# A change to a kernel

A Trainium2 kernel in raw Bass. Each change is traced through the code before it is run; then its result is given, and at the end why.

## The inputs

From the reference program:

~~~python
D_MODEL = 4096
BATCH = 1
SEQ = 256
DEPTH = 1
MLA_HEADS = 16
Q_LORA_RANK = 1024
KV_LORA_RANK = 512
QK_NOPE_DIM = 128
QK_ROPE_DIM = 64
QK_HEAD_DIM = QK_NOPE_DIM + QK_ROPE_DIM
V_HEAD_DIM = 128
MLA_WIDTH = MLA_HEADS * V_HEAD_DIM
ROPE_THETA = 10000.0
Q_BLOCK = 128
DIL_GROUPS = ((128, 1), (512, 4), (2048, 16))
N_DIL_GROUPS = 3
DSWA_HEADS_PER_GROUP = 8
DSWA_HEADS = N_DIL_GROUPS * DSWA_HEADS_PER_GROUP
DSWA_HEAD_DIM = 128
DSWA_QKV_WIDTH = DSWA_HEADS * DSWA_HEAD_DIM
DSWA_WIDTH = DSWA_HEADS_PER_GROUP * DSWA_HEAD_DIM
REL_BUCKETS = 32
REL_MAX_DISTANCE = 1024
DEEPNORM_ALPHA = (2.0 * DEPTH) ** 0.25
DEEPNORM_BETA = (8.0 * DEPTH) ** -0.25
LN_EPS = 1e-5
RMS_EPS = 1e-6
NEG_INF = -1e30
IN_SPLITS = (
    Q_LORA_RANK,
    KV_LORA_RANK + QK_ROPE_DIM,
    DSWA_QKV_WIDTH,
    DSWA_QKV_WIDTH,
    DSWA_QKV_WIDTH,
    MLA_WIDTH,
    DSWA_WIDTH,
    D_MODEL,
    D_MODEL,
)
IN_WIDTH = sum(IN_SPLITS)
DSWA_V_START = IN_OFFSETS[3]
~~~

The reference program's inputs, by name, type and shape:

~~~text
x: float32 [1, 256, 4096]
emb_ln_g: float32 [4096]
emb_ln_b: float32 [4096]
rel_bias: float32 [32, 24]
w_in: float32 [1, 4096, 22080]
q_a_norm_g: float32 [1, 1024]
w_q_b: float32 [1, 1024, 3072]
kv_a_norm_g: float32 [1, 512]
w_kv_b: float32 [1, 512, 4096]
w_o_mla: float32 [1, 2048, 4096]
w_o_dswa: float32 [1, 1024, 4096]
w_out: float32 [1, 4096, 4096]
ln_g: float32 [1, 4096]
ln_b: float32 [1, 4096]
~~~

## The kernel

This version passes the check below. Parts that the changes do not touch are left out, as marked.

~~~python
import numpy as np
from contextlib import ExitStack, contextmanager
import concourse.bass as bass
from concourse import mybir
F32 = mybir.dt.float32
F32R = mybir.dt.float32r
ALU = mybir.AluOpType
ACT = mybir.ActivationFunctionType
AX = mybir.AxisListType
P = 128
D = 4096
SEQ = 256
TT = SEQ // P
Q_RANK, KV_RANK = 1024, 512
MLA_HEADS, NOPE, ROPE, HD = 16, 128, 64, 128
QHD = NOPE + ROPE
MLA_W = MLA_HEADS * HD
GROUPS = ((128, 1), (512, 4), (2048, 16))
NG, GH = len(GROUPS), 8
DS_W = GH * HD
QKV_W = NG * DS_W
BUCKETS, MAX_DIST = 32, 1024
ALPHA = 2.0 ** 0.25
LN_EPS, RMS_EPS, NEG = 1e-5, 1e-6, -1e30
MLA_SCALE, DS_SCALE = QHD ** -0.5, HD ** -0.5
COL_QA = 0
COL_KVA = COL_QA + Q_RANK
COL_DQ = COL_KVA + KV_RANK + ROPE
COL_DK = COL_DQ + QKV_W
COL_DV = COL_DK + QKV_W
COL_GM = COL_DV + QKV_W
COL_GD = COL_GM + MLA_W
COL_RM = COL_GD + DS_W
COL_RD = COL_RM + D
RES, LEN = TT, P
NDR, NDL = 2 * RES - 1, 2 * LEN - 1
ROWLEN = NDR * NDL
PITCH = 768
CW = 512
RING = 4
XPARTS = D // CW
AHEAD = 3
Z_CUTS = (0, 2, 4, 8, 16, 24, 32)
WARM = 3
KT = D // P
QUAD = CW // HD
UNIT_Q = 2 * QHD
KV_PAIRS, OTHER_PAIRS, GATE_PAIRS = 6, 2, 7
PAIRS = KV_PAIRS + OTHER_PAIRS + GATE_PAIRS
QUADS = KT // 2
BLOCK_COLS = [COL_DK + CW * n for n in range(2 * KV_PAIRS)] + [COL_GM + CW, COL_GM + 2 * CW, COL_GM + 3 * CW, COL_RD + 7 * CW] \
    + [COL_RM + CW + CW * n for n in range(2 * GATE_PAIRS)]
K_BLOCK, V_BLOCK, GM_BLOCK = 0, KV_PAIRS, 2 * KV_PAIRS
RM_BLOCK = GM_BLOCK + 2 * OTHER_PAIRS
RD_BLOCKS = [RM_BLOCK + GATE_PAIRS + n for n in range(GATE_PAIRS)] + [GM_BLOCK + 3]
SEVEN = tuple(range(2, QUADS - 1, 2))
NQ = PAIRS * QUADS
RAWS, HIS = 4, 3
def is_seven(g):
    return g % QUADS in SEVEN
def hi_buffer(g):
    return 0 if g == 0 else (g + 1) % HIS
def sevens_before(g):
    return sum(is_seven(n) for n in range(g))
def splits_before(g):
    return g + sevens_before(g)
def pair_loads(p):
    return [(0, 2, BLOCK_COLS[2 * p])] if BLOCK_COLS[2 * p + 1] == BLOCK_COLS[2 * p] + CW else \
        [(i, 1, BLOCK_COLS[2 * p + i]) for i in range(2)]
def quad_arrivals(g):
    return 16 * sum(len(pair_loads(n // QUADS)) for n in range(g % RAWS, g + 1, RAWS))
def gated_pieces(p):
    if p < KV_PAIRS + OTHER_PAIRS - 1:
        return ()
    return (1, 2) if p == KV_PAIRS + OTHER_PAIRS - 1 else (1, 2, 4)
def gated_before(p):
    return sum(len(gated_pieces(n)) for n in range(p))
def positions():
    t, p = np.meshgrid(np.arange(TT), np.arange(P), indexing="ij")
    return TT * p + t
def rope_table():
    inv = np.float32(1.0) / (np.float32(10000.0) ** (np.arange(0, ROPE, 2, dtype=np.float32) / np.float32(ROPE)))
    ang = (positions().astype(np.float32)[:, :, None] * inv[None, None, :].astype(np.float32)).astype(np.float32)
    cos, sin = np.cos(ang.astype(np.float64)), np.sin(ang.astype(np.float64))
    both = np.stack([np.concatenate([cos, cos], -1), np.concatenate([-sin, sin], -1)], 0)
    return np.ascontiguousarray(both.transpose(2, 0, 1, 3).astype(np.float32))
def bucket_table():
# ... lines 88 to 95 left out
    table[b, np.arange(rel.size)] = 1.0
    for g, (window, dil) in enumerate(GROUPS):
        ok = (n % dil == 0) & (n <= window // 2)
        table[BUCKETS + g] = np.where(ok, 0.0, NEG)
    return np.ascontiguousarray(table[:, ::-1])
class Chunk:
    def __init__(self, w, col, per, left, slots, kt, width, side):
        self.w, self.col, self.per, self.left = w, col, per, left
        self.slots, self.kt, self.width, self.side = slots, kt, width, side
class Section:
    def __init__(self, name, turns, chunks):
        self.name, self.turns, self.chunks = name, turns, chunks
        self.per_slot, self.per_chunk = sum(c.slots for c in chunks), len(chunks)
def sections():
    def full(col, per, side, w="in"):
        return Chunk(w, col, per, "h", KT // 2, 2, CW, side)
    def unit(u, per, side):
        return [Chunk("qb", UNIT_Q * u, per * UNIT_Q, "qa", 4, 2, UNIT_Q, side),
                Chunk("kvb", CW * u, per * CW, "kva", 4, 1, CW, side + "_kv")]
# ... lines 115 to 155 left out
SECTIONS, NSLOTS, NCHUNKS = sections()
SEC = {s.name: s for s in SECTIONS}
def at(i, per, base):
    return base if i is None else i * per + base
@contextmanager
def turns(nc, engine, section):
    if section.turns is None:
        yield None
    else:
        with nc.Fori(0, section.turns, engines=(engine.engine,), hint_back_edge=True) as i:
            yield i
def slots_of(section):
    n = 0
    for ci, c in enumerate(section.chunks):
        for j in range(c.slots):
            yield c, ci, j, n
            n += 1
class Steps:
    def __init__(self, engine, sem):
        self.engine, self.sem, self.n, self.i, self.per = engine, sem, 0, None, 0
    def enter(self, i, per):
        self.i, self.per, self.base = i, per, self.n
    def leave(self, turns_):
        if self.i is not None:
            assert self.n - self.base == self.per, (self.sem, self.n - self.base)
            self.n = self.base + self.per * turns_
            self.i = None
    def done(self, ins):
        ins.then_inc(self.sem, 1)
        self.n += 1
    def wait(self):
        self.engine.wait_ge(self.sem, at(self.i, self.per, self.n))
VECTOR_STEPS = {"mla": 3, "dswa": 36, "out": 8}
POOL_STEPS = {"mla": 2}
T_STEPS = (("qa0", 6), ("qa0", 10), ("qa0", 14), ("kva0", 4), ("kva0", 8), ("kva0", 12), ("kva1", 12))
LAST_BLOCKS = D // CW
LAST_STORES = tuple((t, first, n) for t in range(TT) for first, n in ((0, 1), (1, 2), (3, 2), (5, 2), (7, 1)))
ROWS_LO = 32
ROWS = ROWS_LO + 3
def z_piece_of(k):
    return [n for n, end in enumerate(Z_CUTS[1:]) if k < end][0]
def bias_dmas(head):
    return TT if head < QUAD else 1
def bias_arrivals(head):
    return 16 * sum(bias_dmas(n) for n in range(head + 1) if n % 2 == head % 2)
def program(nc, x, emb_g, emb_b, rel_bias, w_in, qa_g, w_qb, kva_g, w_kvb, w_om, w_od, w_out, ln_g, ln_b, out):
# ... lines 202 to 205 left out
    blocks_d = nc.dram_tensor("pair_blocks", (2 * PAIRS, P, TT, CW), F32).ap()
    bias_rows_d = nc.dram_tensor("bias_rows", (NG * GH, PITCH), F32).ap()
    with ExitStack() as ctx:
        K = 1024
        base = (nc.sbuf_base + 31) // 32 * 32
        OPER = base
        RINGS = OPER + 64 * K
        R_A = RINGS + 48 * K
        R_B = R_A + 32 * K
        R_C = R_B + 16 * K
        SMALL = R_C + 32 * K
        def sb(name, at_, shape, dt=F32):
            return nc.alloc_sbuf_tensor_at(name, shape, dt, offset=at_).ap()
        oper_hi = sb("oper_hi", OPER, [P, KT, SEQ], F32R)
        oper_lo = sb("oper_lo", OPER + 32 * K, [P, KT, SEQ], F32R)
        w_raw = sb("w_raw", RINGS, [P, RING, 2 * CW])
        w_hi = sb("w_hi", RINGS + 16 * K, [P, RING, 2 * CW], F32R)
        w_lo = sb("w_lo", RINGS + 32 * K, [P, RING, 2 * CW], F32R)
        x_sb = sb("x_sb", R_A, [P, TT, D])
        am_hi = sb("am_hi", R_A, [P, MLA_HEADS, SEQ], F32R)
        am_lo = sb("am_lo", R_A + 16 * K, [P, MLA_HEADS, SEQ], F32R)
        resid = sb("resid", R_A, [P, TT, D])
        bucket_sb = sb("bucket_sb", R_B, [BUCKETS + NG, ROWLEN])
        rowsb = sb("rowsb", R_B + 4 * K, [NG * GH, PITCH])
        relb = sb("relb", R_B + 8 * K, [BUCKETS + NG, NG * GH])
        t_hi = sb("t_hi", R_A, [P, len(SEVEN), 4, P], F32R)
        t_lo = sb("t_lo", R_A + 14 * K, [P, len(SEVEN), 4, P], F32R)
        h_pair = sb("h_pair", R_A + 28 * K, [P, 2, SEQ])
        t_val = sb("t_val", R_A + 30 * K, [P, 4, P])
        q_raw = [sb(f"q_raw{n}", at_, [P, 4, CW]) for n, at_ in enumerate((R_B, R_B + 8 * K, RINGS + 32 * K, RINGS + 40 * K))]
        q_low = [sb(f"q_low{n}", at_, [P, 4, CW], F32R) for n, at_ in enumerate((R_B, R_B + 8 * K, RINGS + 32 * K, RINGS + 40 * K))]
        q_hi = [sb(f"q_hi{n}", at_, [P, 7, CW], F32R) for n, at_ in enumerate((R_C, RINGS, RINGS + 14 * K))]
        q_sum = [sb(f"q_sum{n}", R_C + 32 * K + 3328 + n * 6 * K, [P, 3, CW]) for n in range(2)]
        q_sum_low = [sb(f"q_sum_low{n}", R_C + 32 * K + 3328 + n * 6 * K, [P, 3, CW], F32R) for n in range(2)]
        c_first = sb("c_first", R_A + 28 * K, [P, 2, CW])
        c_sb = [c_first[:, 0, :], c_first[:, 1, :], sb("c_third", R_C + 14 * K, [P, CW]), sb("c_fourth", RINGS + 28 * K, [P, CW])]
        qa_hi = sb("qa_hi", R_B, [P, Q_RANK // P, SEQ], F32R)
        qa_lo = sb("qa_lo", R_B + 8 * K, [P, Q_RANK // P, SEQ], F32R)
        b_hi = sb("b_hi", R_B, [P, GH, SEQ], F32R)
        b_lo = sb("b_lo", R_B + 8 * K, [P, GH, SEQ], F32R)
        ln_g_row = sb("ln_g_row", R_B, [P, D])
        h_val = sb("h_val", R_C, [P, 4, SEQ])
        gm_sb = sb("gm_sb", R_C, [P, TT, MLA_W])
        gm_sig = sb("gm_sig", R_A, [P, 3, TT, CW])
        kva_hi = sb("kva_hi", R_C + 16 * K, [P, KV_RANK // P, SEQ], F32R)
        kva_lo = sb("kva_lo", R_C + 20 * K, [P, KV_RANK // P, SEQ], F32R)
        qa_sb = sb("qa_sb", R_C + 24 * K, [P, TT, Q_RANK])
        q_sb = sb("q_sb", R_C + 24 * K, [P, TT, 2, QHD])
        v_sb = sb("v_sb", R_C + 27 * K, [P, TT, 2, HD])
        qn_hi = sb("qn_hi", R_C + 29 * K, [P, 2, SEQ], F32R)
        a_sb = sb("a_sb", R_C, [P, TT, CW])
        dv_sb = sb("dv_sb", R_C + 4 * K, [P, TT, CW])
        dqT = sb("dqT", R_C + 8 * K, [P, QUAD, SEQ])
        dkT = sb("dkT", R_C + 12 * K, [P, QUAD, SEQ])
        o_sb = sb("o_sb", R_C + 16 * K, [P, NG, TT, QUAD, HD])
        gate_sb = sb("gate_sb", R_C + 28 * K, [P, TT, CW])
        dk_sb = sb("dk_sb", R_C + 28 * K, [P, TT, CW])
        ln_raw = sb("ln_raw", R_C, [ROWS, D])
        ln_rows_sb = sb("ln_rows_sb", R_C + 16 * K, [ROWS, D], F32R)
        o = SMALL
        ident = sb("ident", o, [P, P])
        rope_sb = sb("rope_sb", o + 512, [P, 2, TT, ROPE])
        kpeT = sb("kpeT", o + 1536, [P, SEQ], F32R)
        NV = 2 * KT + Q_RANK // P + KV_RANK // P
# ... lines 270 to 277 left out
        TAIL = o + 3328
# ... lines 279 to 292 left out
        probsT = sb("probsT", TAIL + 8 * K, [P, 2, TT, SEQ])
        qrope = sb("qrope", R_C + 31 * K, [P, TT, 2, ROPE])
        bias_sb = sb("bias_sb", TAIL, [P, 2, TT * SEQ])
        s_sb = sb("s_sb", TAIL + 4 * K, [P, TT * SEQ])
# ... lines 297 to 306 left out
        acc = [ctx.enter_context(nc.psum_tensor(f"acc{n}", [P, TT, CW], F32)) for n in range(2)]
        BK = [ctx.enter_context(nc.psum_tensor(f"bank{n}", [P, CW], F32)) for n in range(4)]
        bA, bB, bC, bD = BK
        def sem(name):
            return ctx.enter_context(nc.semaphore(name))
        w_loaded = [sem(f"w_loaded{n}") for n in range(RING)]
        w_hi_ready, w_lo_ready, slot_done, acc_free = (sem(n) for n in ("w_hi_ready", "w_lo_ready", "slot_done", "acc_free"))
# ... lines 314 to 348 left out
        weights = {"in": w_in[0], "qb": w_qb[0], "kvb": w_kvb[0], "om": w_om[0], "od": w_od[0], "out": w_out[0]}
        left = {"h": (oper_hi, oper_lo), "qa": (qa_hi, qa_lo), "kva": (kva_hi, kva_lo), "am": (am_hi, am_lo),
                "b": (b_hi, b_lo)}
        block = ctx.enter_context(nc.Block())
        def tok(t):
            return slice(t * P, (t + 1) * P)
        def offsets(t, n):
            return (acc[0][:, 0, :], acc[0][:, 1, :], bA[:, :], bB[:, :], bC[:, :], acc[1][:, 0, :], acc[1][:, 1, :])[(t * LAST_BLOCKS + n) % 7]
        def store(engine, t, first, n):
            cols = slice(first * CW, (first + n) * CW)
            engine.wait_ge(y_done, t * LAST_BLOCKS + first + n)
            engine.dma_start(out_rows[:, t, cols], resid[:, t, cols]).then_inc(stored, 16)
        side_banks = [b[:, :] for b in BK]
        acc_banks = [acc[n][:, t, :] for n in range(2) for t in range(TT)]
        def direct_banks(p):
            return side_banks if p % 2 == 0 else acc_banks
        def mixed_banks(p):
            return direct_banks(p + 1)
        def slot_index(section, i, n):
            return at(i, section.per_slot, section.slot0 + n)
        def chunk_index(section, i, ci):
            return at(i, section.per_chunk, section.chunk0 + ci)
        def wait_slot_done(engine, section, i, n):
            engine.wait_ge(slot_done, at(i, section.per_slot, section.slot0 + n + 1))
        def wait_before_rewrite(engine, semaphore, section, i, n):
            if i is not None or section.slot0 + n >= RING:
                engine.wait_ge(semaphore, at(i, section.per_slot, section.slot0 + n - RING + 1))
        def merge_block(i, c):
            return 0 if i is not None else {"yd6": 6, "yd_last": 7}[c.side]
        def merged_tiles(i, c, j):
            return bass.ds(i * 4 + 2 * (j - 2), 2) if i is not None else slice(4 * merge_block(i, c) + 2 * (j - 2), 4 * merge_block(i, c) + 2 * (j - 1))
        def chunk_ahead(si, n):
            s = SECTIONS[si]
            if n < s.per_slot:
                return [c for c, ci, j, m in slots_of(s) if m == n][0]
            if si + 1 == len(SECTIONS) or s.name == "start":
                return None
            c = SECTIONS[si + 1].chunks[0]
            assert s.turns is None or (c.kt, c.width) == (s.chunks[0].kt, s.chunks[0].width)
            return c
        @block.sync
        def _(sp):
            for n in range(XPARTS):
                cols = slice(n * D // XPARTS, (n + 1) * D // XPARTS)
                sp.dma_start(x_sb[:, :, cols], x_rows[:, :, cols]).then_inc(x_loaded[n], 16)
            sp.wait_ge(x_loaded[XPARTS - 4], 16)
            def quad_loads():
                for g in range(NQ):
                    p, q = g // QUADS, g % QUADS
                    if g == 0:
                        sp.wait_ge(rows_stored, 16)
                    elif g in (2, 3):
                        sp.wait_ge(slot_done, SEC["start"].per_slot - (2 if g == 2 else 0))
                    elif g >= RAWS and is_seven(g - RAWS):
                        sp.wait_ge(raw_free, sevens_before(g - RAWS) + 1)
                    elif g >= RAWS:
                        sp.wait_ge(quad_done, g - RAWS + 1)
                    for i, n, col in pair_loads(p):
                        rows = w_in[0][2 * q * P:(2 * q + 2) * P, col:col + n * CW]
                        sp.dma_start(q_raw[g % RAWS].rearrange("p (a i) n -> p a (i n)", a=2)[:, :, i * CW:(i + n) * CW],
                                     rows.rearrange("(a p) n -> p a n", p=P)).then_inc(q_loaded[g % RAWS], 16)
                sp.wait_ge(quad_done, NQ - 2)
            for s in SECTIONS:
                if s.name == "gates":
                    quad_loads()
                with turns(nc, sp, s) as i:
                    first = [c.col if i is None else sp.snap(i * c.per + c.col) for c in s.chunks]
                    bare = [m for c, _, j, m in slots_of(s) if i is not None and j == 0 and c.col == 0]
                    for c, ci, j, n in slots_of(s):
                        if n not in bare:
                            wait_before_rewrite(sp, w_lo_ready, s, i, n + 1 if n + 1 in bare else n)
                        if s.name == "gates" and n == 3:
                            sp.wait_ge(quad_done, NQ - 1)
                        rows = weights[c.w][j * c.kt * P:(j + 1) * c.kt * P]
                        cols = rows[:, bass.ds(first[ci], c.width)]
                        ring = w_raw[:, n % RING, 0:c.kt * c.width].rearrange("p (a n) -> p a n", a=c.kt)
                        sp.dma_start(ring, cols.rearrange("(a p) n -> p a n", p=P)).then_inc(w_loaded[n % RING], 16)
            for piece in LAST_STORES[0::2]:
                store(sp, *piece)
            sp.wait_ge(stored, 16 * len(LAST_STORES))
        @block.tensor
        def _(pe):
            def product(s, i, c, ci, j, n):
                if j == 0 and (i is not None or s.chunk0 + ci >= 2):
                    pe.wait_ge(acc_free, at(i, s.per_chunk, s.chunk0 + ci - 1))
                pe.wait_ge(w_lo_ready, at(i, s.per_slot, s.slot0 + n + 1))
                hi, lo = left[c.left]
                result = acc[(s.chunk0 + ci) % 2]
                for a in range(c.kt):
                    k = j * c.kt + a
                    first, last = k == 0, k == c.slots * c.kt - 1
                    wh = w_hi[:, n % RING, a * c.width:(a + 1) * c.width]
                    wl = w_lo[:, n % RING, a * c.width:(a + 1) * c.width]
                    for t in range(TT):
                        y = result[:, t, 0:c.width]
                        pe.matmul(y, hi[:, k, tok(t)], wh, start=first, stop=False)
                        pe.matmul(y, hi[:, k, tok(t)], wl, start=False, stop=False)
                        ins = pe.matmul(y, lo[:, k, tok(t)], wh, start=False, stop=last)
                ins.then_inc(slot_done, 1)
            def three(y, hi, lo, wh, wl, start, stop):
                pe.matmul(y, hi, wh, start=start, stop=False)
                pe.matmul(y, hi, wl, start=False, stop=False)
                return pe.matmul(y, lo, wh, start=False, stop=stop)
            def direct_quad(p, q):
                g = p * QUADS + q
                raw_lo, hi = q_low[g % RAWS], q_hi[hi_buffer(g)]
                banks = direct_banks(p)
                pe.wait_ge(q_lo_ready, splits_before(g + 1))
                for i in range(2):
                    for t in range(TT):
                        if q == 0 and p:
                            if i == 0 and t == 0:
                                pe.wait_ge(p1_out, p)
                            else:
                                pe.wait_ge(u_done, 4 * (p - 1) + (1 if i == 0 else 2 if t == 0 else 4))
                        for a in range(2):
                            k = 2 * q + a
                            ins = three(banks[2 * i + t], oper_hi[:, k, tok(t)], oper_lo[:, k, tok(t)], hi[:, 2 * a + i, :],
                                        raw_lo[:, 2 * a + i, :], q == 0 and a == 0, q == QUADS - 1 and a == 1)
                ins.then_inc(quad_done, 1)
            def seven_quad(p, q):
                g, n = p * QUADS + q, SEVEN.index(q)
                raw_lo, hi = q_low[g % RAWS], q_hi[hi_buffer(g)]
                sum_lo = q_sum_low[sevens_before(g) % 2]
                first, last = n == 0, n == len(SEVEN) - 1
                p2, p3, p4, x = direct_banks(p)
                p1, p6, p7, p5 = mixed_banks(p)
                if p == 0 and first:
                    pe.wait_ge(acc_free, 4)
                    pe.wait_ge(t_lo_ready, len(SEVEN))
                elif first:
                    pe.wait_ge(c_done, 4 * p)
                k1, k2 = 2 * q, 2 * q + 1
                pe.wait_ge(q_lo_ready, splits_before(g) + 1)
                three(p1, oper_hi[:, k1, tok(0)], oper_lo[:, k1, tok(0)], hi[:, 0, :], raw_lo[:, 0, :], first, last)
                three(p3, oper_hi[:, k2, tok(1)], oper_lo[:, k2, tok(1)], hi[:, 1, :], raw_lo[:, 1, :], False, False)
                three(p2, oper_hi[:, k2, tok(0)], oper_lo[:, k2, tok(0)], hi[:, 2, :], raw_lo[:, 2, :], False, False)
                three(p4, t_hi[:, n, 3, :], t_lo[:, n, 3, :], hi[:, 3, :], raw_lo[:, 3, :], False, False).then_inc(raw_free, 1)
                pe.wait_ge(q_lo_ready, splits_before(g) + 2)
                three(p5, t_hi[:, n, 0, :], t_lo[:, n, 0, :], hi[:, 4, :], sum_lo[:, 0, :], first, last)
                three(p7, t_hi[:, n, 1, :], t_lo[:, n, 1, :], hi[:, 5, :], sum_lo[:, 1, :], first, last)
                three(p6, t_hi[:, n, 2, :], t_lo[:, n, 2, :], hi[:, 6, :], sum_lo[:, 2, :], first, last).then_inc(quad_done, 1)
            def column_pairs():
                pe.wait_ge(nT_val, KV_RANK // P)
                pe.wait_ge(kpe_lo_ready, 1)
                for p in range(PAIRS):
                    for q in range(QUADS):
                        if q in SEVEN:
                            seven_quad(p, q)
                        else:
                            direct_quad(p, q)
                pe.wait_ge(p1_out, PAIRS)
                pe.wait_ge(u_done, 4 * PAIRS)
            def last_slots(s, j0):
                for t in range(TT):
                    for j in range(j0, KT // 2):
                        if t == 0:
                            pe.wait_ge(w_lo_ready, s.slot0 + j + 1)
                        for a in range(2):
                            k, y = 2 * j + a, acc[1][:, t, :]
                            wh = w_hi[:, j % RING, a * CW:(a + 1) * CW]
                            wl = w_lo[:, j % RING, a * CW:(a + 1) * CW]
                            pe.matmul(y, oper_hi[:, k, tok(t)], wh, start=False, stop=False)
                            pe.matmul(y, oper_hi[:, k, tok(t)], wl, start=False, stop=False)
                            ins = pe.matmul(y, oper_lo[:, k, tok(t)], wh, start=False, stop=k == KT - 1)
                    ins.then_inc(last_ps, 1)
            def hT_pair(b):
                pe.wait_ge(z_ready, TT * (z_piece_of(2 * b + 1) + 1))
                if b >= 4:
                    pe.wait_ge(hT_val, 2 * (b - 4) + 2)
                for a in range(2):
                    k = 2 * b + a
                    for t in range(TT):
                        ins = pe.transpose(BK[b % 4][:, a * SEQ + t * P:a * SEQ + (t + 1) * P],
                                           x_sb[:, t, k * P:(k + 1) * P], ident)
                ins.then_inc(hT_ps, 1)
            def first_product(j, c):
# ... lines 526 to 531 left out
                for a in range(2):
                    for t in range(TT):
                        y, k = acc[0][:, t, :], 2 * j + a
                        pe.matmul(y, oper_hi[:, k, tok(t)], wh[a], start=k == 0, stop=False)
                        pe.matmul(y, oper_hi[:, k, tok(t)], wl[a], start=False, stop=False)
                if j + 2 < KT // 2:
                    hT_pair(j + 2)
                pe.wait_ge(hT_lo, 2 * j + 2)
                for a in range(2):
                    for t in range(TT):
                        y, k = acc[0][:, t, :], 2 * j + a
                        ins = pe.matmul(y, oper_lo[:, k, tok(t)], wh[a], start=False, stop=k == KT - 1)
                ins.then_inc(slot_done, 1)
            def bias_rows():
                pe.wait_ge(bias_in, 64)
                half = (ROWLEN + 1) // 2
                for n, bank in ((0, bA), (1, bB)):
                    w = min(half, ROWLEN - n * half)
                    ins = pe.matmul(bank[0:NG * GH, 0:w], relb[:, :], bucket_sb[:, n * half:n * half + w],
                                    start=True, stop=True)
                ins.then_inc(rows_ps, 1)
            def norm_pair(src, b, event):
                bank = BK[event % 2]
                if event >= 2:
                    pe.wait_ge(nT_val, 2 * event - 2)
                for a in range(2):
                    for t in range(TT):
                        ins = pe.transpose(bank[:, a * SEQ + t * P:a * SEQ + (t + 1) * P],
                                           src[:, t, (2 * b + a) * P:(2 * b + a + 1) * P], ident)
                ins.then_inc(nT_ps, 1)
# ... lines 562 to 610 left out
            def heads_T(g, i, free):
                pe.wait_ge(acc_free, free)
                pe.wait_ge(dk_loaded, at(i, 16 * NG, 16 * (g + 1)))
                for n, (src, bank) in enumerate(((dk_sb, bA), (dk_sb, bB), (a_sb, bC), (a_sb, bD))):
                    for hh in range(2):
                        for t in range(TT):
                            h = 2 * (n % 2) + hh
                            ins = pe.transpose(bank[:, hh * SEQ + t * P:hh * SEQ + (t + 1) * P],
                                               src[:, t, h * HD:(h + 1) * HD], ident)
                    ins.then_inc(dT_ps, 1)
# ... lines 621 to 728 left out
            def shift_to_rows(t):
                pe.wait_ge(shift_ready, t + 1)
                pe.transpose(bD[0:ROWS, tok(t)], shift_cols[:, t, 0:ROWS], ident).then_inc(shift_ps, 1)
            def offset_block(t, n):
                e = t * LAST_BLOCKS + n
                if e == 0:
                    pe.wait_ge(ln_lo, 4)
                pe.wait_ge(shift_rows_ready, t + 1)
                if e in (5, 6):
                    pe.wait_ge(last_taken, e - 4)
                elif e >= 7:
                    pe.wait_ge(y_done, e - 6)
                pe.matmul(offsets(t, n), shift_rows[:, tok(t)], ln_rows_sb[:, n * CW:(n + 1) * CW],
                          start=True, stop=True).then_inc(offsets_ps, 1)
            shift_to_rows(0)
# ... lines 744 to 750 left out
        def _(act):
# ... lines 752 to 756 left out
            def split_hi(s, i, c, n):
                act.wait_ge(w_loaded[n % RING], at(i, s.per_slot // RING * 16, ((s.slot0 + n) // RING + 1) * 16))
                wait_before_rewrite(act, slot_done, s, i, n)
                w = c.kt * c.width
                act.activation(w_hi[:, n % RING, 0:w], w_raw[:, n % RING, 0:w], ACT.Copy).then_inc(w_hi_ready, 1)
            def root(event):
                act.wait_ge(var_ready, event)
                act.activation(stat[:, 2:4], stat[:, 0:2], ACT.Sqrt).then_inc(sqrt_ready, 1)
            def hT_pair(b):
                act.wait_ge(hT_ps, b + 1)
                for a in range(2):
                    k = 2 * b + a
                    if k >= 4:
                        act.wait_ge(hT_lo, k - 3)
                    act.activation(h_val[:, k % 4, :], BK[b % 4][:, a * SEQ:(a + 1) * SEQ], ACT.Identity,
                                   scale=gains[:, k:k + 1], bias=gains[:, KT + k:KT + k + 1]).then_inc(hT_val, 1)
            def sums_of_squares(src, width, event):
                for t in range(TT):
                    if event or t:
                        act.wait_ge(sumsq_ready, TT * event + t)
                    act.activation(junk[:, 0:width], src[:, t, 0:width], ACT.Square,
                                   accum_out=stat[:, 4 + t:5 + t]).then_inc(sumsq_ready, 1)
            def t_high(n):
                act.wait_ge(t_made, n + 1)
                act.activation(t_hi[:, n, :, :], t_val[:, :, :], ACT.Copy).then_inc(t_hi_ready, 1)
            def quad_high(g):
                r, h = g % RAWS, hi_buffer(g)
                if g >= HIS:
                    act.wait_ge(quad_done, g - HIS + 1)
                elif g == 1:
                    act.wait_ge(w_lo_ready, SEC["start"].per_slot)
                    act.wait_ge(slot_done, SEC["start"].per_slot - 1)
                elif g == 2:
                    act.wait_ge(quad_done, 1)
                if is_seven(g):
                    act.wait_ge(sums_ready, sevens_before(g) + 1)
                else:
                    act.wait_ge(q_loaded[r], quad_arrivals(g))
                act.activation(q_hi[h][:, 0:4, :], q_raw[r][:, :, :], ACT.Copy).then_inc(q_hi_ready, 1)
                if is_seven(g):
                    act.activation(q_hi[h][:, 4:7, :], q_sum[sevens_before(g) % 2][:, :, :], ACT.Copy).then_inc(q_hi_ready, 1)
            def first_product_out(p):
                act.wait_ge(quad_done, p * QUADS + QUADS - 1)
                if p:
                    act.wait_ge(fourth_stored, 16 * p)
                    act.wait_ge(blocks_stored, 32 * p)
                act.activation(c_sb[0], mixed_banks(p)[0], ACT.Copy).then_inc(p1_out, 1)
            def gate_pair(p):
                for n in gated_pieces(p):
                    c = {1: c_sb[3], 2: c_sb[2], 4: c_first[:, :, :]}[n]
                    act.wait_ge(c_done, 4 * p + n)
                    act.activation(c, c, ACT.Sigmoid).then_inc(c_gated, 1)
            def column_pairs():
                for g in range(NQ):
                    p, q = g // QUADS, g % QUADS
                    if p and q == 1:
                        first_product_out(p - 1)
                    quad_high(g)
                    if p and q == 2:
                        gate_pair(p - 1)
                first_product_out(PAIRS - 1)
                act.wait_ge(quad_done, NQ - 1)
                for n in range(AHEAD):
                    split_hi(SEC["gates"], None, SEC["gates"].chunks[0], n)
                gate_pair(PAIRS - 1)
            def norm_val(gain0, b, event):
                act.wait_ge(nT_ps, event + 1)
                for a in range(2):
                    k = 2 * b + a
                    if event >= 2:
                        act.wait_ge(nT_lo, 2 * event + a - 3)
                    act.activation(n_val[:, (2 * event + a) % 4, :], BK[event % 2][:, a * SEQ:(a + 1) * SEQ], ACT.Identity,
                                   scale=gains[:, gain0 + k:gain0 + k + 1]).then_inc(nT_val, 1)
            def mla_side(step, u1, h1, amd):
                if step == 1:
                    act.wait_ge(qnT_ps, u1)
                    act.activation(qn_hi[:, :, :].rearrange("p a b -> p (a b)"), bA[:, :], ACT.Copy).then_inc(qn_hi_ready, 1)
                    act.wait_ge(qpT_ps, u1)
                    for half in range(2):
                        ins = act.activation(qp_hi[half * ROPE:(half + 1) * ROPE, :, :].rearrange("p a b -> p (a b)"),
                                             bC[0:ROPE, :], ACT.Copy)
                    ins.then_inc(qp_hi_ready, 1)
                    act.wait_ge(knT_ps, u1)
                    act.activation(kn_hi[:, :, :].rearrange("p a b -> p (a b)"), bB[:, :], ACT.Copy).then_inc(kn_hi_ready, 1)
                elif step == 3:
# ... lines 842 to 854 left out
            def att(g, i, j):
                kw = SEQ if g == 0 else P
                if j == 2:
                    for n, (dst, bank) in enumerate(((dkT, bA), (dqT, bC))):
                        act.wait_ge(dT_ps, at(i, 4 * NG, 4 * g + 2 * n + 1))
                        act.activation(dst[:, 0:2, :], bank[:, :].rearrange("p (a b) -> p a b", a=2), ACT.Copy).then_inc(dTA_ready, 1)
# ... lines 861 to 963 left out
            for t in range(TT):
                act.wait_ge(var_ready, 4 + t)
                act.activation(stat[:, 2 + t:3 + t], stat[:, t:t + 1], ACT.Sqrt).then_inc(sqrt_ready, 1)
                act.wait_ge(shift_ps, t + 1)
                act.activation(shift_rows[:, tok(t)], bD[0:ROWS, tok(t)], ACT.Copy).then_inc(shift_rows_ready, 1)
            for piece in LAST_STORES[1::2]:
                store(act, *piece)
        @block.vector
        def _(dve):
            steps = Steps(dve, vector_step)
            def split_lo(s, i, c, n):
                dve.wait_ge(w_hi_ready, at(i, s.per_slot, s.slot0 + n + 1))
                wait_before_rewrite(dve, slot_done, s, i, n)
                w = c.kt * c.width
                dve.tensor_tensor(w_lo[:, n % RING, 0:w], w_raw[:, n % RING, 0:w], w_hi[:, n % RING, 0:w].bitcast(F32),
                                  ALU.subtract).then_inc(w_lo_ready, 1)
            def after_root(event):
                dve.wait_ge(sqrt_ready, event)
                steps.done(dve.reciprocal(stat[:, 6:8], stat[:, 2:4]))
                steps.wait()
                steps.done(dve.tensor_tensor(stat[:, 2:4], stat[:, 6:8], stat[:, 6:8], ALU.mult))
                steps.wait()
                steps.done(dve.tensor_tensor(stat[:, 2:4], stat[:, 2:4], stat[:, 0:2], ALU.mult))
                steps.wait()
                steps.done(dve.tensor_scalar(stat[:, 2:4], stat[:, 2:4], -0.5, 1.5, ALU.mult, ALU.add))
                steps.wait()
                steps.done(dve.tensor_tensor(stat[:, 6:8], stat[:, 6:8], stat[:, 2:4], ALU.mult))
                steps.wait()
            def aggregate(partials):
                for t in range(TT):
                    ins = dve.bn_aggr(pair[:, t, :], partials[:, t, :, :].rearrange("p a b -> p (a b)"))
                steps.done(ins)
                steps.wait()
                dve.tensor_scalar(stat[:, 0:2], pair[:, :, 1], 1.0, LN_EPS, ALU.mult, ALU.add).then_inc(var_ready, 1)
                dve.tensor_copy(stat[:, 4:6], pair[:, :, 0])
            def hT_pair(b):
                k, v = 2 * b, h_val[:, 2 * b % 4:2 * b % 4 + 2, :]
                dve.wait_ge(hT_val, k + 2)
                dve.tensor_copy(oper_hi[:, k:k + 2, :], v).then_inc(hT_hi, 2)
                dve.wait_ge(hT_hi, k + 2)
                dve.tensor_tensor(oper_lo[:, k:k + 2, :], v, oper_hi[:, k:k + 2, :].bitcast(F32), ALU.subtract).then_inc(hT_lo, 2)
            def evacuate(s, i, n, pieces):
                wait_slot_done(dve, s, i, n - 1)
                for dst, src in pieces:
                    ins = dve.tensor_copy(dst, src)
                ins.then_inc(acc_free, 1)
# ... lines 1010 to 1026 left out
            def t_low(n):
                dve.wait_ge(t_hi_ready, n + 1)
                dve.tensor_tensor(t_lo[:, n, :, :], t_val[:, :, :], t_hi[:, n, :, :].bitcast(F32), ALU.subtract).then_inc(t_lo_ready, 1)
            def quad_sums(g):
                r, m = g % RAWS, sevens_before(g)
                raw, out_ = q_raw[r], q_sum[m % 2]
                dve.wait_ge(q_loaded[r], quad_arrivals(g))
                if m >= 2:
                    before = [n for n in range(g) if is_seven(n)][-2]
                    dve.wait_ge(quad_done, before + 1)
                a21 = raw[:, 1:2, :].broadcast_to([P, 2, CW])
                dve.tensor_tensor(out_[:, 0:2, :], a21, raw[:, 3::-3, :], ALU.add).then_inc(sum_step, 1)
# ... lines 1039 to 1042 left out
            def quad_low(g):
                r, h = g % RAWS, hi_buffer(g)
                dve.wait_ge(q_hi_ready, splits_before(g) + 1)
                dve.tensor_tensor(q_low[r], q_raw[r], q_hi[h][:, 0:4, :].bitcast(F32), ALU.subtract).then_inc(q_lo_ready, 1)
                if is_seven(g):
                    m = sevens_before(g) % 2
                    dve.wait_ge(q_hi_ready, splits_before(g) + 2)
                    dve.tensor_tensor(q_sum_low[m], q_sum[m], q_hi[h][:, 4:7, :].bitcast(F32), ALU.subtract).then_inc(q_lo_ready, 1)
            def mixed_out(p):
                p1, p6, p7, p5 = mixed_banks(p)
                c0, c1, c2, c3 = c_sb
                dve.wait_ge(p1_out, p + 1)
                dve.tensor_tensor(c1, c0, p6, ALU.subtract).then_inc(u_done, 1)
                dve.wait_ge(u_done, 4 * p + 1)
                dve.tensor_tensor(c2, c1, p7, ALU.add).then_inc(u_done, 1)
                dve.wait_ge(u_done, 4 * p + 2)
                dve.tensor_tensor(c1, c1, p5, ALU.add).then_inc(u_done, 1)
                dve.tensor_tensor(c3, c2, p5, ALU.add).then_inc(u_done, 1)
            def direct_out(p):
                p2, p3, p4, x = direct_banks(p)
                c0, c1, c2, c3 = c_sb
                dve.wait_ge(quad_done, (p + 1) * QUADS)
                dve.wait_ge(u_done, 4 * (p + 1))
                dve.tensor_tensor(c3, x, c3, ALU.subtract).then_inc(c_done, 1)
                dve.tensor_tensor(c2, p4, c2, ALU.subtract).then_inc(c_done, 1)
                dve.tensor_tensor(c0, p2, c0, ALU.add).then_inc(c_done, 1)
                dve.tensor_tensor(c1, p3, c1, ALU.add).then_inc(c_done, 1)
            def column_pairs():
                for g in range(NQ):
# ... lines 1072 to 1082 left out
                    if g == 1:
                        dve.wait_ge(slot_done, SEC["start"].per_slot)
                        dve.tensor_copy(qa_sb[:, :, CW:2 * CW], acc[1][:, :, :]).then_inc(acc_free, 1)
                mixed_out(PAIRS - 1)
# ... lines 1087 to 1090 left out
            def scale_latent(src, width, event, part):
                if part == 0:
                    dve.wait_ge(sumsq_ready, TT * event)
                    dve.tensor_scalar(stat[:, 0:2], stat[:, 4:6], 1.0 / width, RMS_EPS, ALU.mult, ALU.add).then_inc(var_ready, 1)
                elif part == 1:
                    after_root(event + 1)
                else:
                    for t in range(TT):
                        ins = dve.tensor_scalar(src[:, t, 0:width], src[:, t, 0:width], stat[:, 6 + t:7 + t], None, ALU.mult)
                    ins.then_inc(normed, 1)
            def norm_split(hi, lo, b, event):
                for a in range(2):
                    k, v = 2 * b + a, n_val[:, (2 * event + a) % 4, :]
                    dve.wait_ge(nT_val, 2 * event + a + 1)
                    dve.tensor_copy(hi[:, k, :], v).then_inc(nT_hi, 1)
                    dve.wait_ge(nT_hi, 2 * event + a + 1)
                    dve.tensor_tensor(lo[:, k, :], v, hi[:, k, :].bitcast(F32), ALU.subtract).then_inc(nT_lo, 1)
            def silu(dst, src, sigmoids):
                dve.wait_ge(gate_sig, sigmoids)
                dve.tensor_tensor(dst, dst, src, ALU.mult).then_inc(acc_free, 1)
# ... lines 1111 to 1145 left out
            def evacuate_q(s, i, n):
                wait_slot_done(dve, s, i, n - 1)
                a = acc[SEC["unit0"].chunk0 % 2][:, :, 0:UNIT_Q].rearrange("p t (h d) -> p t h d", h=2)
                unit1 = at(i, 1, {"unit0": 1, "mla": 2, "mla7": 8}[s.name])
                for t in range(TT):
                    ins = dve.tensor_copy(q_sb[:, t], a[:, t])
                ins.then_inc(acc_free, 1)
            def evacuate_kv(s, i, n):
                wait_slot_done(dve, s, i, n - 1)
                a = acc[(SEC["unit0"].chunk0 + 1) % 2][:, :, :].rearrange("p t (h x d) -> p t h x d", h=2, x=2)
                for t in range(TT):
                    dve.tensor_copy(k_sb[:, t], a[:, t, :, 0])
                    ins = dve.tensor_copy(v_sb[:, t], a[:, t, :, 1])
                ins.then_inc(acc_free, 1)
# ... lines 1160 to 1191 left out
            def side(s, i, c, ci, j, n):
# ... lines 1193 to 1265 left out
                elif c.side == "ym" and j == 0:
                    wait_slot_done(dve, s, i, n - 1)
                    if s.name != "merge0":
                        dve.wait_ge(sig_m_loaded, at(i, 16, 16 if i is not None else 16 * GATE_PAIRS))
                    dve.tensor_tensor(ym, prev[:, :, :], sig_m, ALU.mult).then_inc(acc_free, 1)
                elif c.side in ("yd", "yd6", "yd_last"):
# ... lines 1272 to 1277 left out
                    if j in (2, 3):
                        k = merged_tiles(i, c, j)
                        dve.wait_ge(m_hi, at(i, 2, 2 * merge_block(i, c) + j - 1))
                        dve.tensor_tensor(oper_lo[:, k, :], BK[j - 2][:, :].rearrange("p (a b) -> p a b", a=2),
                                          oper_hi[:, k, :].bitcast(F32), ALU.subtract).then_inc(m_lo, 1)
                    if c.side == "yd_last" and j in (8, 10):
                        rows_again(None, 0, (j - 8) // 2)
# ... lines 1285 to 1315 left out
            def residual(s, i, n, block0, prev):
                dve.wait_ge(slot_done, at(i, s.per_slot, s.slot0 + n))
                blocks = SEC["out"].per_chunk
                dve.wait_ge(h_done, at(i, blocks, block0 + 1))
                cols = bass.ds(i * (blocks * CW) + block0 * CW, CW) if i is not None else slice(block0 * CW, (block0 + 1) * CW)
                y = resid[:, :, cols]
                dve.scalar_tensor_tensor(out=y, in0=y, scalar=ALPHA, in1=prev[:, :, :], op0=ALU.mult,
                                         op1=ALU.add).then_inc(acc_free, 1)
                dve.wait_ge(acc_free, at(i, blocks, SEC["out0"].chunk0 + block0 + 1))
                part = bass.ds(i * blocks + block0, 1) if i is not None else slice(block0, block0 + 1)
                for t in range(TT):
                    ins = dve.bn_stats(ybn[:, t, part, :].rearrange("p a b -> p (a b)"), resid[:, t, cols])
                steps.done(ins)
            def scale_by_gain(block0, cols, loaded):
                dve.wait_ge(ln_g_loaded[block0 % 2], loaded)
                g = ln_g_row.rearrange("p (a n) -> p a n", a=1)[:, :, cols].broadcast_to([P, TT, CW])
                steps.wait()
                steps.done(dve.tensor_tensor(resid[:, :, cols], resid[:, :, cols], g, ALU.mult))
# ... lines 1334 to 1375 left out
            def z_block(n):
                cols = slice(Z_CUTS[n] * P, Z_CUTS[n + 1] * P)
                for t in range(TT):
                    dve.tensor_scalar(x_sb[:, t, cols], x_sb[:, t, cols], stat[:, 4 + t:5 + t],
                                      stat[:, 6 + t:7 + t], ALU.subtract, ALU.mult).then_inc(z_ready, 1)
# ... lines 1381 to 1426 left out
            def last_root(t):
# ... lines 1428 to 1445 left out
                steps.wait()
                dve.tensor_tensor(lo, shift, hi, ALU.subtract).then_inc(shift_ready, 1)
                cols = slice(last * CW, D)
                dve.wait_ge(ln_g_loaded[last % 2], 16 * (last // 2 + 1))
                steps.done(dve.tensor_tensor(resid[:, t, cols], resid[:, t, cols], ln_g_row[:, cols], ALU.mult))
            def finish(t, n):
                y = resid[:, t, n * CW:(n + 1) * CW]
                dve.wait_ge(offsets_ps, t * LAST_BLOCKS + n + 1)
                dve.scalar_tensor_tensor(out=y, in0=y, scalar=stat[:, 6 + t:7 + t], in1=offsets(t, n),
                                         op0=ALU.mult, op1=ALU.add).then_inc(y_done, 1)
# ... lines 1456 to 1466 left out
        def _(pool):
# ... lines 1468 to 1510 left out
            pool.wait_ge(blocks_stored, 32 * PAIRS)
            pool.wait_ge(quad_done, NQ)
            for k in range(3):
                pool.dma_start(gm_sb[:, :, (k + 1) * CW:(k + 2) * CW], blocks_d[GM_BLOCK + k]).then_inc(gm_loaded, 16)
# ... lines 1515 to 1517 left out
                def one(i):
                    pool.wait_ge(acc_free, at(i, 2, chunks0))
                    rotate(q_sb[:, :, :, NOPE:QHD], qrope, q_roped, shape)
# ... lines 1521 to 1544 left out
            for n in range(D // CW):
# ... lines 1546 to 1548 left out
                if n == GATE_PAIRS:
                    break
                pool.wait_ge(acc_free, SEC["merge0"].chunk0 + 2 * n + 1)
                pool.dma_start(sig_m[:, :, :], blocks_d[RM_BLOCK + n]).then_inc(sig_m_loaded, 16)
            first = SEC["out0"].slot0
# ... lines 1554 to 1557 left out
            for n in range(D // CW):
                cols = slice(n * CW, (n + 1) * CW)
                pool.wait_ge(slot_done, first + (KT // 2) * n)
                if n >= 2:
                    pool.wait_ge(h_done, n - 1)
                pool.dma_start(resid[:, :, cols], x_rows[:, :, cols]).then_inc(x_again[n % 2], 16)
                for row, vec in enumerate((emb_g, emb_b)):
                    pool.dma_start(emb_rows[n % 2][:, row, :], vec[cols].rearrange("(a n) -> a n", a=1).broadcast_to([P, CW])
                                   ).then_inc(emb_loaded[n % 2], 16)
                pool.wait_ge(slot_done, first + (KT // 2) * n + 3)
                pool.dma_start(ln_g_row[:, cols], ln_g[0:1, cols].broadcast_to([P, CW])).then_inc(ln_g_loaded[n % 2], 16)
                if n == 2:
                    pool.wait_ge(ln_zeroed, 1)
                    for at_ in (0, ROWS_LO):
                        pool.dma_start(ln_raw[at_:at_ + 2, :], ln_g[0:1, :].broadcast_to([2, D])).then_inc(ln_raw_loaded, 16)
                        pool.dma_start(ln_raw[at_ + 2:at_ + 3, :], ln_b[0:1, :]).then_inc(ln_raw_loaded, 16)
def kernel(x, emb_ln_g, emb_ln_b, rel_bias, w_in, q_a_norm_g, w_q_b, kv_a_norm_g, w_kv_b, w_o_mla, w_o_dswa, w_out,
           ln_g, ln_b):
# ... lines 1576 to 1582 left out
    for name, value in given.items():
        a = np.ascontiguousarray(value)
        arrays[f"in_{name}"] = a
        args.append(nc.dram_tensor(f"in_{name}", a.shape, mybir.dt.from_np(a.dtype), kind="ExternalInput").ap())
    out = nc.dram_tensor("out_h", (1, SEQ, D), F32, kind="ExternalOutput").ap()
# ... lines 1588 to 1590 left out
~~~

## The check

Each version is built for the chip and then run in the instruction-level simulator with its race detector on. The run must end, and the outputs must be finite and agree with the reference within bounds. A version can fail by a data race, a semaphore race, a deadlock, NaN or inf, wrong values, a read of memory that it has not written, or a refusal by the build. The simulator fills memory that was never written with NaN and refuses most reads of bytes that still belong to an earlier tile. The race detector takes semaphore waits and drains, with what follows from them, as order. Queue order serves between TensorE's matmuls and transposes, except in the row-tile case below; on another engine it does not order a compute instruction's write after an earlier compute instruction's read, whatever the distance. It also counts as data races, when nothing orders them, two engines on one PSUM bank and 32-partition quadrant, reads included; two matmuls from different row tiles of one tiling mode into one bank and quadrant; and two Pool instructions in which different Q7 cores both read or both write the same 16 partitions, the cores being counted from each operand's start partition. A wait on an engine's compute instruction covers its earlier compute instructions. Most reads of SBUF or PSUM bytes last written under another tensor's name are refused, padding included.

## Change 1, to the kernel above

~~~diff
--- before.py
+++ after.py
@@ -55,11 +55,16 @@
 RD_BLOCKS = [RM_BLOCK + GATE_PAIRS + n for n in range(GATE_PAIRS)] + [GM_BLOCK + 3]
 SEVEN = tuple(range(2, QUADS - 1, 2))
 NQ = PAIRS * QUADS
-RAWS, HIS = 4, 3
+RAWS = 4
 def is_seven(g):
     return g % QUADS in SEVEN
 def hi_buffer(g):
-    return 0 if g == 0 else (g + 1) % HIS
+    if is_seven(g):
+        return sevens_before(g) % 2
+    return 0 if g == 0 else 2 + (g - sevens_before(g) + 1) % 2
+def hi_user_before(g):
+    users = [n for n in range(g) if hi_buffer(n) == hi_buffer(g)]
+    return users[-1] if users else None
 def sevens_before(g):
     return sum(is_seven(n) for n in range(g))
 def splits_before(g):
@@ -234,11 +239,11 @@
         t_val = sb("t_val", R_A + 30 * K, [P, 4, P])
         q_raw = [sb(f"q_raw{n}", at_, [P, 4, CW]) for n, at_ in enumerate((R_B, R_B + 8 * K, RINGS + 32 * K, RINGS + 40 * K))]
         q_low = [sb(f"q_low{n}", at_, [P, 4, CW], F32R) for n, at_ in enumerate((R_B, R_B + 8 * K, RINGS + 32 * K, RINGS + 40 * K))]
-        q_hi = [sb(f"q_hi{n}", at_, [P, 7, CW], F32R) for n, at_ in enumerate((R_C, RINGS, RINGS + 14 * K))]
+        q_hi = [sb(f"q_hi{n}", at_, [P, w, CW], F32R) for n, (at_, w) in enumerate(((R_C, 7), (RINGS, 7), (RINGS + 14 * K, 4), (RINGS + 22 * K, 4)))]
         q_sum = [sb(f"q_sum{n}", R_C + 32 * K + 3328 + n * 6 * K, [P, 3, CW]) for n in range(2)]
         q_sum_low = [sb(f"q_sum_low{n}", R_C + 32 * K + 3328 + n * 6 * K, [P, 3, CW], F32R) for n in range(2)]
         c_first = sb("c_first", R_A + 28 * K, [P, 2, CW])
-        c_sb = [c_first[:, 0, :], c_first[:, 1, :], sb("c_third", R_C + 14 * K, [P, CW]), sb("c_fourth", RINGS + 28 * K, [P, CW])]
+        c_sb = [c_first[:, 0, :], c_first[:, 1, :], sb("c_third", R_C + 14 * K, [P, CW]), sb("c_fourth", RINGS + 30 * K, [P, CW])]
         qa_hi = sb("qa_hi", R_B, [P, Q_RANK // P, SEQ], F32R)
         qa_lo = sb("qa_lo", R_B + 8 * K, [P, Q_RANK // P, SEQ], F32R)
         b_hi = sb("b_hi", R_B, [P, GH, SEQ], F32R)
@@ -399,10 +404,8 @@
                         sp.wait_ge(rows_stored, 16)
                     elif g in (2, 3):
                         sp.wait_ge(slot_done, SEC["start"].per_slot - (2 if g == 2 else 0))
-                    elif g >= RAWS and is_seven(g - RAWS):
-                        sp.wait_ge(raw_free, sevens_before(g - RAWS) + 1)
                     elif g >= RAWS:
-                        sp.wait_ge(quad_done, g - RAWS + 1)
+                        sp.wait_ge(raw_free, g - RAWS + 1)
                     for i, n, col in pair_loads(p):
                         rows = w_in[0][2 * q * P:(2 * q + 2) * P, col:col + n * CW]
                         sp.dma_start(q_raw[g % RAWS].rearrange("p (a i) n -> p a (i n)", a=2)[:, :, i * CW:(i + n) * CW],
@@ -454,6 +457,17 @@
                 raw_lo, hi = q_low[g % RAWS], q_hi[hi_buffer(g)]
                 banks = direct_banks(p)
                 pe.wait_ge(q_lo_ready, splits_before(g + 1))
+                if q:
+                    parts = [(i, t, a) for i in range(2) for t in range(TT) for a in range(2)]
+                    for i, t, a in parts:
+                        ins = pe.matmul(banks[2 * i + t], oper_hi[:, 2 * q + a, tok(t)], raw_lo[:, 2 * a + i, :], start=False, stop=False)
+                    ins.then_inc(raw_free, 1)
+                    for i, t, a in parts:
+                        y, k = banks[2 * i + t], 2 * q + a
+                        pe.matmul(y, oper_hi[:, k, tok(t)], hi[:, 2 * a + i, :], start=False, stop=False)
+                        ins = pe.matmul(y, oper_lo[:, k, tok(t)], hi[:, 2 * a + i, :], start=False, stop=q == QUADS - 1 and a == 1)
+                    ins.then_inc(quad_done, 1)
+                    return
                 for i in range(2):
                     for t in range(TT):
                         if q == 0 and p:
@@ -464,8 +478,9 @@
                         for a in range(2):
                             k = 2 * q + a
                             ins = three(banks[2 * i + t], oper_hi[:, k, tok(t)], oper_lo[:, k, tok(t)], hi[:, 2 * a + i, :],
-                                        raw_lo[:, 2 * a + i, :], q == 0 and a == 0, q == QUADS - 1 and a == 1)
+                                        raw_lo[:, 2 * a + i, :], a == 0, False)
                 ins.then_inc(quad_done, 1)
+                pe.sem_inc(raw_free, 1)
             def seven_quad(p, q):
                 g, n = p * QUADS + q, SEVEN.index(q)
                 raw_lo, hi = q_low[g % RAWS], q_hi[hi_buffer(g)]
@@ -480,10 +495,14 @@
                     pe.wait_ge(c_done, 4 * p)
                 k1, k2 = 2 * q, 2 * q + 1
                 pe.wait_ge(q_lo_ready, splits_before(g) + 1)
-                three(p1, oper_hi[:, k1, tok(0)], oper_lo[:, k1, tok(0)], hi[:, 0, :], raw_lo[:, 0, :], first, last)
-                three(p3, oper_hi[:, k2, tok(1)], oper_lo[:, k2, tok(1)], hi[:, 1, :], raw_lo[:, 1, :], False, False)
-                three(p2, oper_hi[:, k2, tok(0)], oper_lo[:, k2, tok(0)], hi[:, 2, :], raw_lo[:, 2, :], False, False)
-                three(p4, t_hi[:, n, 3, :], t_lo[:, n, 3, :], hi[:, 3, :], raw_lo[:, 3, :], False, False).then_inc(raw_free, 1)
+                four = ((p1, oper_hi[:, k1, tok(0)], oper_lo[:, k1, tok(0)]), (p3, oper_hi[:, k2, tok(1)], oper_lo[:, k2, tok(1)]),
+                        (p2, oper_hi[:, k2, tok(0)], oper_lo[:, k2, tok(0)]), (p4, t_hi[:, n, 3, :], t_lo[:, n, 3, :]))
+                for m, (y, b_hi_, b_lo_) in enumerate(four):
+                    ins = pe.matmul(y, b_hi_, raw_lo[:, m, :], start=m == 0 and first, stop=False)
+                ins.then_inc(raw_free, 1)
+                for m, (y, b_hi_, b_lo_) in enumerate(four):
+                    pe.matmul(y, b_hi_, hi[:, m, :], start=False, stop=False)
+                    pe.matmul(y, b_lo_, hi[:, m, :], start=False, stop=m == 0 and last)
                 pe.wait_ge(q_lo_ready, splits_before(g) + 2)
                 three(p5, t_hi[:, n, 0, :], t_lo[:, n, 0, :], hi[:, 4, :], sum_lo[:, 0, :], first, last)
                 three(p7, t_hi[:, n, 1, :], t_lo[:, n, 1, :], hi[:, 5, :], sum_lo[:, 1, :], first, last)
@@ -781,13 +800,11 @@
                 act.activation(t_hi[:, n, :, :], t_val[:, :, :], ACT.Copy).then_inc(t_hi_ready, 1)
             def quad_high(g):
                 r, h = g % RAWS, hi_buffer(g)
-                if g >= HIS:
-                    act.wait_ge(quad_done, g - HIS + 1)
-                elif g == 1:
+                if hi_user_before(g) is not None:
+                    act.wait_ge(quad_done, hi_user_before(g) + 1)
+                elif g:
                     act.wait_ge(w_lo_ready, SEC["start"].per_slot)
-                    act.wait_ge(slot_done, SEC["start"].per_slot - 1)
-                elif g == 2:
-                    act.wait_ge(quad_done, 1)
+                    act.wait_ge(slot_done, SEC["start"].per_slot)
                 if is_seven(g):
                     act.wait_ge(sums_ready, sevens_before(g) + 1)
                 else:
~~~

### Trace

1. The diff, hunk by hunk.
 - `HIS` goes. `hi_buffer` puts seven-quads on buffers 0/1 and direct quads on 2/3 (quad 0 stays on 0). `hi_user_before` is new.
 - `q_hi` becomes four buffers: R_C (7 wide), RINGS (7), RINGS+14K (4), RINGS+22K (4). `c_fourth` moves to RINGS+30K.
 - SP quad loads wait on `raw_free` at g-3 for every g >= 4.
 - `direct_quad` with q > 0 issues its `raw_lo` products first, increments `raw_free`, then does the rest. With q == 0 it keeps `three` and ends with `pe.sem_inc(raw_free, 1)`.
 - `seven_quad` reorders its first four products the same way.
 - `quad_high` waits for the previous user of its buffer, or for the end of the start section.

2. Buffer sequence. QUADS = 16, SEVEN = 2,4,...,14 (seven entries), NQ = 240.
 - g=0 → 0, g=1 → 2+(1-0+1)%2 = 2, g=2 → 0, g=3 → 2+(3-1+1)%2 = 3, g=4 → 1, g=5 → 2, g=6 → 0, g=7 → 3.
 - Middle: g=15 has sevens_before 7, 15-7+1 = 9 → 3. g=16 gives 16-7+1 = 10 → 2, with previous user 13.
 - Last: g=236 is seven number 103 → 1. g=237 has 237-104+1 = 134 → 2. g=238 is seven number 104 → 0. g=239 has 239-105+1 = 135 → 3.
 - Sevens always get a 7-wide buffer, so `[:, 4:7, :]` stays in bounds.

3. Layout in bytes. A row of CW fp32 is 2K.
 - q_hi[0] is R_C..+14K, followed by `c_third` at 14K..16K.
 - q_hi[1] is RINGS 0..14K, q_hi[2] 14K..22K, q_hi[3] 22K..30K, and `c_fourth` 30K..32K.
 - q_raw[2] starts at 32K. Nothing overlaps inside the quad phase, and the total space does not grow.

4. Entry into the rings. Could q_hi[2], q_hi[3] or q_hi[1] overwrite start weights still in use?
 - g=1, 3 and 4 have no earlier user, so each waits for `w_lo_ready` and `slot_done` at `SEC["start"].per_slot`.
 - That covers DVE's reads of `w_raw` and PE's reads of `w_hi`. g=2 waits for `quad_done` 1, the release of buffer 0.
 - Could the stronger slot count deadlock? The loop of the printed Scalar `column_pairs` holds only quad and output work, and the Vector one already waits for the same full count at g == 1. No cycle shows in the printed lines.

5. Accumulation flags.
 - A direct quad with q == 0 starts each bank with a == 0. Later quads use start=False.
 - In the seven-quad, p1 gets start at `m == 0 and first` on its raw_lo product, the first matmul into that bank for the pair. p2, p3 and p4 were started by q == 0.
 - The bank's remaining products follow without start. The sums keep all their terms.

6. Counts of `raw_free`. Each quad gives one increment, so g+1 after quad g, and the SP wait g-3 names quad g-4.
 - For q > 0 the increment is on the last matmul that reads `raw_lo`; later matmuls do not read it. Taken without quad 0's increments, that hand-over is sound.

7. Quad 0 of each pair: `ins.then_inc(quad_done, 1)` is followed by `pe.sem_inc(raw_free, 1)`. Does that increment mean that the reads are done?
 - The Trainium skill's PSUM page states that a sequencer-only semaphore operation waits only for dispatch of earlier instructions, and can fire while a matmul is in flight.
 - SP for g=4 waits for `raw_free` >= 1, then overwrites `q_raw[0]`, the bytes of `q_low[0]` that quad 0's matmuls read.
 - No other wait stands in that branch; the old `quad_done` wait is gone. By the hardware rule this is an unordered read and write. Whether the checker separates sequencer from engine here is not settled by the printed lines: they say that a wait on an engine's compute instruction covers its earlier compute instructions. This stays a strong possibility.

8. Exit from the quad phase. Who reuses the ring bytes, and on which waits? None of these lines changed.
 - SP ends `quad_loads` with `sp.wait_ge(quad_done, NQ - 2)`, then loads gates slots 0..2 into `w_raw`, at RINGS 0..12K.
 - That count, 238, means quad 237 is done. q_hi[1]'s last user is quad 236, so these bytes are free.
 - Slot 3, at 12K..16K, waits for `quad_done` 239. It touches q_hi[1] (quad 236) and q_hi[2] (quad 237), both finished.

9. Scalar at the exit: `act.wait_ge(quad_done, NQ - 1)`, then `split_hi(SEC["gates"], None, ..., n)` for n = 0, 1, 2.
 - `w_hi` starts at RINGS+16K with 4K slots: slot 0 is 16K..20K, slot 1 is 20K..24K, slot 2 is 24K..28K.
 - Under the old mapping quad 239 used (239+1)%3 = 0, at R_C, so 239 completed quads freed the ring. Now quad 239 uses q_hi[3] at 22K..30K.
 - Slots 1 and 2 overlap it. The gates chunk definition is left out, but a 768-element chunk (3K) would still reach 20K..23K.

10. Does another wait order those writes after quad 239's matmuls?
 - `split_hi` waits for `w_loaded`, from a DMA released at `quad_done` 238.
 - `wait_before_rewrite(act, slot_done, ...)` asks for slot0+n-3, a count of start slots finished long ago.
 - `first_product_out(PAIRS - 1)` waits for `quad_done` 14*16+15 = 239.
 - `gate_pair(PAIRS - 1)`, which waits for `c_done` and so for `quad_done` 240, comes after the three splits.
 - Quad 239 is a direct quad with q = 15. Its second loop reads `hi[:, 2 * a + i, :]`, all of 22K..30K, and signals `quad_done` 240 only at its end. Nothing orders the Scalar writes behind it.

11. Size of the window: the split of slot 1 follows about one activation after quad 238 ends, while quad 239 has 24 matmuls of 512 columns to run. The accesses can really overlap, so quad 239 may also read converted gate weights under the `q_hi` name. The missing order exists on every schedule.

12. `c_fourth` at 30K..32K: `w_hi` slot 3 reuses 28K..32K. It is not among the three early splits, so the move itself adds no fault in the printed exit code.

13. Weighing. The early suspicion is the detached `sem_inc`, which lets the g=4 load overwrite quad 0's operand; it would be reported as a data race, with a possible semaphore race beside it. The certain fault is at the phase's end: Scalar writes `w_hi` slots 1 and 2 over q_hi[3] while TensorE may still read it for quad 239. Both lead to an unordered access pair, so a data-race report is forecast. Reading another tensor's bytes is only a secondary form of the same fault.

Verdict before the run: it fails with a data race (chance of passing: 4 in 100).

### Result

The version failed with a data race.

~~~text
RaceCondition: Single-core race (core 0)
WRITE(q_raw0_65) without proper synchronization with prior op READ(q_low0_69) which is PE instruction #856, but this WRITE is only synchronized with PE instructions through #848. The current op is SDMA packets on HWDGE queue of SP (qSPDynamicHW) engines 0,1,2,3,4,5,6,7,8,9,10,11,12,13,14,15 (#76 on engine 0).
Prior Instruction I-2956 :  PE Matmult out=[dt.float32@bank1_set:[[512, 128], [1, 512]]] in=[dt.float32r@q_low0_69_set:[[2048, 128], [1, 512]], dt.float32r@oper_hi_49_set+128:[[8192, 128], [1, 128]]] start_tensor_calc=False stop_tensor_calc=False tile_size=(128, 128) tile_position=(0, 0) 
Current Instruction I-290 :  SP DMACopy wait:S[raw_free]>=1 out=[dt.float32@q_raw0_65_set:[[2048, 128], [1024, 2], [1, 1024]]] in=[dt.float32@in_w_in_set+22614592:[[22080, 128], [2826240, 2], [1, 1024]]] queue=qSPDynamicHW mode=Copy oob_is_err=True cce_op=AluOpType.bypass single_packet=False ant_dge_precooked=True  update:S[q_loaded0]+=16
~~~

## Trying a fix

Step 7 found this: with `raw_free` >= 1 the load is synchronized with PE only through #848, not #856, quad 0's read of `q_low0`. The increment must ride on the last `raw_lo` matmul. Steps 9 to 11 hold too: Scalar's `NQ - 1` wait must become `NQ` for q_hi[3].

~~~diff
--- before.py
+++ after.py
@@ -478,8 +478,11 @@
                         for a in range(2):
                             k = 2 * q + a
-                            ins = three(banks[2 * i + t], oper_hi[:, k, tok(t)], oper_lo[:, k, tok(t)], hi[:, 2 * a + i, :],
-                                        raw_lo[:, 2 * a + i, :], a == 0, False)
+                            y = banks[2 * i + t]
+                            pe.matmul(y, oper_hi[:, k, tok(t)], hi[:, 2 * a + i, :], start=a == 0, stop=False)
+                            ins = pe.matmul(y, oper_hi[:, k, tok(t)], raw_lo[:, 2 * a + i, :], start=False, stop=False)
+                            if i == 1 and t == TT - 1 and a == 1:
+                                ins.then_inc(raw_free, 1)
+                            ins = pe.matmul(y, oper_lo[:, k, tok(t)], hi[:, 2 * a + i, :], start=False, stop=False)
                 ins.then_inc(quad_done, 1)
-                pe.sem_inc(raw_free, 1)
             def seven_quad(p, q):
                 g, n = p * QUADS + q, SEVEN.index(q)
@@ -833,5 +836,5 @@
                         gate_pair(p - 1)
                 first_product_out(PAIRS - 1)
-                act.wait_ge(quad_done, NQ - 1)
+                act.wait_ge(quad_done, NQ)
                 for n in range(AHEAD):
                     split_hi(SEC["gates"], None, SEC["gates"].chunks[0], n)
~~~

The `raw_free` increment now completes with the last read of `raw_lo` in each pair's quad 0, and the count stays at one per quad. Scalar writes `w_hi` only after quad 239, whose inputs and `p1_out` come before that wait, so no printed cycle arises. No space is added. What remains is a hand-over in left-out lines at the phase's entry or exit, which the first race may have hidden; the printed byte ranges and counts make that less likely. Chance of passing: 85 in 100.

The patched version passed the check.

The pass confirms the attached increment; the exit hunk was not tested alone, and nothing ran on a chip. Both faults are cured, with more order than needed: slot 0 (16K..20K) misses q_hi[3], so its split loses its overlap with quad 239. Each "must" is too strong: SP could wait on `quad_done`, and `NQ` is needed only before slot 1. Quad 239's "inputs" include Vector's `q_low[3]`, not ordered before Scalar's wait.

## Why change 1 failed

The deciding rule is on the Trainium skill's PSUM page: a sequencer instruction waits only until earlier ones are dispatched, so its increment is no completion signal. Before the change SP waited for `quad_done` here, which rides on the quad's last matmul. By the same page a chip would be exposed too: the load could replace weights that quad 0 still reads. Not run on a chip.

The trace in hindsight. Step 7 decided it, with the right pair, wait and rule. Its "This stays a strong possibility" is too weak: the message shows that the checker gives the detached increment no cover of the read that it reports. That settles its doubt.

Step 13 calls the phase-end overlap "The certain fault" and leaves the detached increment an "early suspicion"; the reported race is the detached one, at g=4.

The second fault, steps 9 to 11, follows from the printed lines, but no run reported it. Step 11's "about one activation" is one short: after quad 238 come the copy in `first_product_out` and the split of slot 0, and only then the split of slot 1. The missing order does not depend on that count. The patched version does not have it: `act.wait_ge(quad_done, NQ)` stands before all three splits. Step 4's no-cycle finding covers printed lines only; the pass of the patched version shows no deadlock.

To carry over. When a change frees a buffer early through a new semaphore, check that each increment sits on the last engine instruction that reads the buffer, on a later instruction of that engine whose completion covers that read, on a drain, or behind a wait that covers that read. A separate sequencer increment is not enough by itself. When it also remaps buffers, recompute which one the last trip uses and test the waits of the next phase against it.
